# A change to a kernel

A Trainium2 kernel in raw Bass. Each change is traced through the code before it is run; then its result is given, and at the end why.

## The inputs

From the reference program:

~~~python
D_MODEL = 1024
BATCH = 1
SEQ = 256
DEPTH = 2
CTX_LEN = 256
GRID_W = 64
N_BRANCH = 4
BRANCH_W = D_MODEL // 2
RET_HEADS = 4
RET_DH = BRANCH_W // RET_HEADS
RET_CHUNK = 128
SC_KERNEL = 3
CF_KERNEL = 31
ATT_HEADS = 8
ATT_KV_HEADS = 2
ATT_DH = BRANCH_W // ATT_HEADS
ATT_KV_W = ATT_KV_HEADS * ATT_DH
ATT_BLOCK = 128
WINDOW = 128
ROPE_BASE = 10000.0
ROPE_AXIS_FREQS = ATT_DH // 4
EPS = 1e-6
NEG_INF = -1e30
IN_NAMES = ('ret_q', 'ret_k', 'ret_v', 'ret_z',
            'sc_b', 'sc_c', 'sc_x', 'sc_z',
            'cf_glu', 'cf_z',
            'att_q', 'att_k', 'att_v', 'att_z',
            'merge_gates')
IN_SIZES = (BRANCH_W, BRANCH_W, BRANCH_W, BRANCH_W,
            BRANCH_W, BRANCH_W, BRANCH_W, BRANCH_W,
            2 * BRANCH_W, BRANCH_W,
            BRANCH_W, ATT_KV_W, ATT_KV_W, BRANCH_W,
            N_BRANCH * D_MODEL)
IN_TOTAL = sum(IN_SIZES)
N_MIXERS = 2
N_A = (DEPTH + 1) // 2
N_B = DEPTH // 2
D_RNN = D_MODEL
RG_BLOCKS = 4
def setup_inputs(seed=0):
    out = dict(first_inputs(seed))
    for name, value in second_inputs(seed + 1).items():
        if name != "x":
            out[name + "_2"] = value
    return out
def setup_inputs(seed=0):
    import zlib
    import numpy as np
    out = dict(_drawn_inputs(seed))
    spreads = {}
    factors = {'cf_conv_b': 6.894,
     'cf_ln_b': 8.0,
     'att_sink': 8.0,
     'ffn_conv_b_2': 7.082,
     'rg_conv_b_2': 4.303,
     'rg_ba_2': 48.635,
     'rg_bx_2': 22.341,
     'gla_b_alpha_2': 8.0}
    for name, (base, spread) in spreads.items():
        noise = np.random.default_rng([zlib.crc32(name.encode()), seed]).standard_normal(out[name].shape)
        drawn = base * np.exp(spread * noise) if base else spread * noise
        out[name] = jnp.asarray(drawn.astype(out[name].dtype))
    for name, factor in factors.items():
        out[name] = (out[name] * factor).astype(out[name].dtype)
    return out
~~~

## The kernel

This version passes the check below. Parts that the changes do not touch are left out, as marked.

~~~python
from contextlib import ExitStack
import numpy as np
import concourse.bass as bass
from concourse import mybir
F32 = mybir.dt.float32
F32R = mybir.dt.float32r
ACT = mybir.ActivationFunctionType
ALU = mybir.AluOpType
AX_X = mybir.AxisListType.X
P = 128
D = 1024
KT = D // P
S = 256
ST = S // P
BW = 512
BT = BW // P
HEADS = 4
# ... lines 18 to 25 left out
GLA_H = 4
GLA_DK = 128
EPS = 1e-6
LEVELS = (1, 2, 4, 8, 16, 32, 64)
RING = 3
# ... lines 31 to 36 stand in the diff
LATE_IN = 8
ADDED = 6
# ... lines 39 to 51 left out
MOD_SLOTS = 4
MOD_LATER = 2
LATE = 8 * P
# ... lines 55 to 65 left out
    def does(self, *names):
        self.n += 1
        for name in names:
            assert name not in self.now, name
            self.now[name] = self.n
        return self.sem, 1
    def did(self, name):
        if name in self.now:
            return self.sem, self.now[name]
        return self.sem, (self.known[name] if self.known is not None else 1)
def program(nc, io, counts):
    ctx = ExitStack()
    with ctx:
# ... lines 79 to 91 left out
        def used(slab):
# ... lines 93 to 107 left out
        h_hi, h_lo = (h[:, :, 16:16 + 2 * S] for h in h_parts)
# ... lines 109 to 111 left out
        in_hi, in_lo = (both_hi, h_hi), (both_lo, h_lo)
        w_parts = [sbuf(n, PARTS * KT * P, F32R)[:].rearrange("p (u t n) -> p u t n", u=PARTS, t=KT) for n in ("w_hi", "w_lo")]
# ... lines 114 to 135 left out
        gla_a = tables[0:16, at + LATE:at + LATE + 512]
# ... lines 137 to 139 left out
        arena_r = sbuf("arena_r", arena_cols, F32R)
# ... lines 141 to 195 left out
        xc, gel, rr, tt_, ix, a2 = (carve(6168 + 2048 * i, KT, S) for i in range(6))
# ... lines 197 to 212 left out
        act_t = work[0:4]
# ... lines 214 to 248 left out
        def x_half(t, h):
            return xT[:, 4 * t + 2 * h:4 * t + 2 * h + 2, S:2 * S]
        def x_block(t, k):
            return xT[:, 4 * t + k // 2, S + P * (k % 2):S + P * (k % 2) + P]
# ... lines 253 to 258 stand in the diff
            return xT[:, gain_at[tag]:gain_at[tag] + 4, 0:S]
# ... lines 260 to 269 left out
        def x_sums(t):
            return small[:, 14 + 2 * t:16 + 2 * t]
# ... lines 272 to 277 left out
        def two(t):
            return t[:].rearrange("p (a s) -> p a s", a=2)
        def pair_tile(k):
            return dve_t[k // 2][:, S * (k % 2):S * (k % 2) + S]
        def bank(name):
            return psum[bank_at[name] % BANKS]
        stream, w_units, unit_of = [], [], {}
# ... lines 285 to 297 left out
        def split_until(tile):
            i = unit_of[tile]
            u = i
            for v in range(i + 1, min(i + AHEAD + 1, len(w_units))):
                if w_units[v][2] != "rg late" or w_units[i][2] == "rg late":
                    u = v
            return u
# ... lines 305 to 364 left out
        def ffn_slabs(l):
# ... lines 366 to 370 left out
            for c in range(4):
                for k0 in range(0, FT, 8):
                    n = min(8, FT - k0)
                    for j in range(2):
                        unit_of[f"down {l}.{c}.{k0}.{j}"] = len(w_units)
                        w_units.append((len(stream), j, f"ffn {l}"))
# ... lines 377 to 389 stand in the diff
        ffn_slabs(0)
# ... lines 391 to 400 left out
        def side_tiles(l):
# ... lines 402 to 404 left out
            first, mid = (2, (1, 3)) if l == 0 else (2 * BT, (1,))
# ... lines 406 to 423 left out
        def _(pe):
            state_ = dict(bank=0, layer=0)
            def take(name):
                n = slab_of[name]
                pe.wait_ge(*landed(n))
                return slot_of(n)
            def open_bank(name):
                n = state_["bank"]
                state_["bank"] += 1
                bank_at[name] = n
                if n >= BANKS:
                    pe.wait_ge(*emptied(order[n - BANKS]))
                order.append(name)
                return psum[n % BANKS]
            order = []
            def keep_clock(n):
                b = state_["bank"]
                if b >= BANKS:
                    pe.wait_ge(*emptied(order[b - BANKS]))
                for _ in range(n):
                    pe.matmul(psum[b % BANKS][:, 0:S], ones, tables[:, 0:S], start=True, stop=True)
            def tile(name, w, c0, rhs, n, free=None):
# ... lines 446 to 449 left out
                m.then_inc(*tensor.does("filled " + name, *([f"used {free}"] if free else [])))
            def unit(name):
                u = unit_of[name]
                pe.wait_ge(*scalar.did(f"hi {u}"))
                pe.wait_ge(*vector.did(f"lo {u}"))
                return w_hi[u % PARTS], w_lo[u % PARTS], f"used unit {u}"
            def part(h, s0):
                return lambda k, n: h[:, k, s0:s0 + n]
            def tokens(views):
                return lambda k, n: views[state_["layer"]][:, k, 0:n]
            def three_products(out, ws, k, hi, lo, start, stop):
                pe.matmul(out, ws[0][:, k, :], hi, start=start, stop=False)
                pe.matmul(out, ws[0][:, k, :], lo, start=False, stop=False)
                return pe.matmul(out, ws[1][:, k, :], hi, start=False, stop=stop)
            def both_parts(name):
                def ready(k):
                    pe.wait_ge(*scalar.did(f"hi {name}.{k}"))
                    pe.wait_ge(*vector.did(f"lo {name}.{k}"))
                return ready
            def project(name, n, hi=tokens(in_hi), lo=tokens(in_lo), ready=None, tiles=KT):
# ... lines 470 to 475 left out
                else:
# ... lines 477 to 482 left out
                    for k in range(tiles):
                        pe.matmul(out[:, 0:n], w[0][:, k, :], lo(k, n), start=False, stop=False)
                    pe.wait_ge(*vector.did(f"lo {u}"))
# ... lines 486 to 502 stand in the diff
                for t in range(tiles):
                    m = pe.transpose(out[:, P * t:P * t + P], src[:, P * t:P * t + P], ident)
                m.then_inc(*tensor.does("filled turned " + name))
            def shift_rows(i):
# ... lines 507 to 511 left out
                m.then_inc(*tensor.does(f"filled shift row {i}"))
            def shift_cols(i):
                pe.wait_ge(*scalar.did(f"shift row {i}"))
# ... lines 515 to 535 left out
            for l in range(2):
# ... lines 537 to 539 left out
                if l == 0:
                    pe.wait_ge(early_landed, 16)
                    for i in range(6):
                        out = open_bank(f"c row {i}")
                        pe.wait_ge(*vector.did(f"c diag {i}"))
                        pe.matmul(out[:], ones_pp, c_diag[i], start=True, stop=True)\
                            .then_inc(*tensor.does(f"filled c row {i}"))
# ... lines 547 to 556 left out
                todo = first_tiles(l)
# ... lines 558 to 562 left out
                else:
# ... lines 564 to 566 left out
                    late = (lambda k, n: x1_hi[:, k, :]), (lambda k, n: x1_lo[:, k, :])
# ... lines 568 to 734 left out
            def turn_x(i):
# ... lines 736 to 741 left out
                m.then_inc(*tensor.does(f"filled x turned {i}"))
            def gain_rows(tag):
                pe.wait_ge(*scalar.did(f"row diag {tag}"))
                for i in range(2):
# ... lines 746 to 749 left out
                    m.then_inc(*tensor.does(f"filled gain row {tag}.{i}"))
            def norm_turned(name, idle):
                outs = []
                for t in range(ST):
                    keep_clock(idle[t])
                    pe.wait_ge(*vector.did(f"row scale {name}.{t}"))
                    for k in range(KT):
                        if t == 0 and k % 2 == 0:
                            outs.append(open_bank(f"{name} turned {k // 2}"))
                        m = pe.matmul(outs[k // 2][:, S * (k % 2) + P * t:S * (k % 2) + P * t + P], x_block(t, k),
# ... lines 760 to 767 stand in the diff
                        slot = unit_of[names[0]] % PARTS
                        def products(k, t):
                            out = outs[t][:, 0:2 * P].rearrange("p (a n) -> p a n", a=2)
                            rows = slice(P * t, P * t + P)
                            hi, lo = (w[:, slot:slot + 2, k - k0, :] for w in w_parts)
                            pe.matmul(out, part(h_hi, k)[:, rows], hi, start=k == 0, stop=False)
# ... lines 774 to 790 stand in the diff
                                    ready(k)
                                m = products(k, t)
                            done = [f"filled rows {tag}.{c}.{t}"] if last else []
                            if t == ST - 1:
                                done += [u[2] for u in units]
                            if done:
                                m.then_inc(*tensor.does(*done))
            def down_chunks(l):
                return lambda c: [(k0, min(k0 + 8, FT), [f"down {l}.{c}.{k0}.{j}" for j in range(2)]) for k0 in range(0, FT, 8)]
# ... lines 800 to 809 stand in the diff
                rows_out(f"ffn {l}", down_chunks(l), ff_part, both_parts(f"ff {l}"), False)
# ... lines 811 to 815 left out
            late = (lambda k, n: g_hi[:, k, :]), (lambda k, n: g_lo[:, k, :])
            pe.wait_ge(*scalar.did("shift hi n2 0"))
            pe.wait_ge(*vector.did("shift lo n2 0"))
# ... lines 819 to 838 stand in the diff
            gain_rows("rg")
            block_out("rg")
# ... lines 841 to 856 stand in the diff
                out = open_bank(f"alpha {hd}")
# ... lines 858 to 864 stand in the diff
                if n:
# ... lines 866 to 918 left out
        def _(sp):
# ... lines 920 to 932 left out
            def mod_blocks(l, pair, half):
# ... lines 934 to 936 left out
                for m in blocks if half is None else blocks[half_at:] if half else blocks[:half_at]:
                    n = mod_slot_of[m]
                    before = mod_order[n - MOD_SLOTS] if n >= MOD_SLOTS else None
# ... lines 940 to 995 left out
        def _(act):
            def evacuate(name, dst, func=ACT.Copy, also=(), last=True, **kw):
                act.wait_ge(*tensor.did("filled " + name))
                names = list(also) + ([f"emptied {name}"] if last else [])
                src = bank(name)[0:dst.shape[0], 0:int(np.prod(dst.shape[1:]))]
                if len(dst.shape) == 3:
                    src = src.rearrange("p (a b) -> p a b", a=dst.shape[1])
                return nc.scalar.activation(dst, src, func, **kw)\
                    .then_inc(*scalar.does(*names))
# ... lines 1005 to 1029 left out
            def late_evacuate(name, dst, func=ACT.Identity, also=()):
                act.wait_ge(*vector.did("scaled " + name))
                out = bank(name)
                nc.scalar.activation(dst, out[:, 2:LATE_N], func, bias=late_bias(name))\
                    .then_inc(*scalar.does(*also, f"emptied {name}"))
# ... lines 1035 to 1095 left out
            for l in range(2):
# ... lines 1097 to 1282 left out
                if l:
                    for n in range(EARLY_GATES):
                        act.wait_ge(*scalar.did(f"gate raw {l}.{n}"))
                        nc.scalar.activation(early_gate(n), early_gate(n), ACT.Sigmoid).then_inc(*scalar.does(f"gate {l}.{n}"))
# ... lines 1287 to 1314 left out
                else:
                    act.wait_ge(*vector.did("fin_gain"))
                    nc.scalar.activation(fin_root, fin_w2, ACT.Sqrt, bias=eps).then_inc(*scalar.does("fin_root"))
# ... lines 1318 to 1338 left out
            def sum_squares(src, ready, scratch, total, name):
                act.wait_ge(*ready)
                nc.scalar.activation(scratch, src, ACT.Square, accum_out=total).then_inc(*scalar.does(name))
            def row_sum(tag, c, t):
                if c:
                    act.wait_ge(*scalar.did(f"row sum {tag}.{c - 1}.{t}"))
# ... lines 1345 to 1351 stand in the diff
            def root(dst, src, ready, name):
                act.wait_ge(*ready)
                nc.scalar.activation(dst, src, ACT.Sqrt, scale=1.0 / D, bias=eps).then_inc(*scalar.does(name))
            def row_root(tag, t):
                root(row_dev(t), row_total(t), vector.did(f"row total {tag}.{t}"), f"row dev {tag}.{t}")
            def x_root(tag, t):
                root(x_dev(t), x_total(t), vector.did(f"x total {tag}.{t}"), f"x dev {tag}.{t}")
            def gain_diag(tag, n):
                l, q = gain_of[tag]
# ... lines 1361 to 1391 stand in the diff
            def ffn(l):
                fw, fb = param("ff_w", 2, FF_K), param("ff_b", 2)
                m = 0
                for i in range(11):
# ... lines 1396 to 1412 left out
                            .then_inc(*scalar.does(f"gelu {l}.{n}"))
# ... lines 1414 to 1426 stand in the diff
                        split_to(unit_of[f"down {l}.{c}.{k0}.1"])
# ... lines 1428 to 1438 left out
            def ff_high(l, n):
                act.wait_ge(*vector.did(f"ff_act {l}.{n}"))
                nc.scalar.activation(ff_part(h_hi, n), ff_act[:, n, :], ACT.Copy).then_inc(*scalar.does(f"hi ff {l}.{n}"))
            rw, rb = param("rg_w", RG_K), param("rg_b")
            act.wait_ge(*vector.did("xb z"))
            for n in range(KT):
                split_to(min(unit_of["rgx 0"] + PARTS + n, unit_of["rgg 3"]))
                late_evacuate(f"rgx {n}", xb_pad[:, n, RG_K - 1:], also=[f"xb {n}"])
                act.wait_ge(*scalar.did(f"xb {n}"))
                nc.scalar.activation(xc[:, n, :], xb_pad[:, n, 0:S], ACT.Identity, scale=rw[:, 0, n:n + 1],
                                     bias=rb[:, n:n + 1]).then_inc(*scalar.does(f"xc0 {n}"))
# ... lines 1450 to 1487 stand in the diff
            for t in range(ST):
                x_root("fin", t)
            block_rows("rg", "ffg 0.0")
            boundary("rg", "n3 0", "ffg 0.0", "ffn 0")
# ... lines 1492 to 1497 stand in the diff
            for hd in range(GLA_H):
# ... lines 1499 to 1539 left out
                high_tile("gla", gla_o, "gla_y", n)
# ... lines 1541 to 1545 left out
        def _(dve):
            def step(ins, *names):
                ins.then_inc(*vector.does(*names))
            def after(name):
                dve.wait_ge(*vector.did(name))
# ... lines 1551 to 1559 left out
            def normed(name, groups, gain, shift, hi=h_hi, lo=h_lo):
# ... lines 1561 to 1568 left out
                def low(i):
                    dve.wait_ge(*scalar.did(f"hi {name}.{i}"))
                    after(f"normed {name}.{i}")
                    for g in groups:
                        sl = slice(S * g, S * g + S)
                        ins = nc.vector.scalar_tensor_tensor(lo[:, i, sl], dve_t[i % 4][:, sl], shift(i, g),
                                                             hi[:, i, sl].bitcast(F32), ALU.add, ALU.subtract)
                        step(ins, *([f"lo {name}.{i}"] if g == groups[-1] else []))
# ... lines 1577 to 1585 left out
            def late_scale(name):
                filled(name)
                step(nc.vector.tensor_copy(late_bias(name), bank(name)[:, 0:1]))
                out = bank(name)[:, 2:LATE_N]
                step(nc.vector.tensor_tensor(out, out, stat2[:, 0:S], ALU.mult), f"scaled {name}")
# ... lines 1591 to 1606 left out
            def low_part(name, dst, src, hi):
                dve.wait_ge(*scalar.did("hi " + name))
                step(nc.vector.tensor_tensor(dst, src, hi.bitcast(F32), ALU.subtract), "lo " + name)
            def split_for(tile):
                split_to(split_until(tile))
# ... lines 1612 to 1693 left out
            for l in range(2):
# ... lines 1695 to 1910 left out
                for n, (hd, g) in enumerate(units):
# ... lines 1912 to 1917 left out
                        step(nc.vector.scalar_tensor_tensor(stat2[:], table("behind"), log_g[:, l, 0, hd:hd + 1], stat2[:],
                                                            ALU.mult, ALU.add), f"expo {l}.{hd}")
# ... lines 1920 to 1930 left out
                    if n >= 2:
                        dve.wait_ge(*tensor.did("filled ro %d.%d.%d" % (l, *units[n - 2])))
# ... lines 1933 to 1939 left out
                att = [(g, t, q) for g in groups for t in range(BT) for q in range(ST)]
# ... lines 1941 to 1963 left out
                def att_weights(i):
# ... lines 1965 to 1986 left out
                dve.wait_ge(*tensor.did("filled ro %d.%d.%d" % (l, *units[-1])))
# ... lines 1988 to 1997 stand in the diff
                def gate_branch(a, n):
# ... lines 1999 to 2129 left out
            def row_stored(tag, c, t):
                dve.wait_ge(*scalar.did(f"row sum {tag}.{c}.{t}"))
                if c == 0 and t == 0:
                    dve.wait_ge(*scalar.did(f"gain row {tag}.1"))
                step(nc.vector.tensor_tensor(y_rows(t)[:, c, :], bank(f"rows {tag}.{c}.{t}")[:, 0:S],
                                             gain_row(tag)[:, c, :], ALU.mult),
                     f"row stored {tag}.{c}.{t}", f"emptied rows {tag}.{c}.{t}")
            def row_totalled(tag, t):
                dve.wait_ge(*scalar.did(f"row sum {tag}.3.{t}"))
                step(nc.vector.tensor_reduce(row_total(t), row_sums(t), AX_X, ALU.add), f"row total {tag}.{t}")
            def row_inverse(tag, t):
                dve.wait_ge(*scalar.did(f"row dev {tag}.{t}"))
                step(nc.vector.reciprocal(row_inv(t), row_dev(t)), f"row inv {tag}.{t}")
                after(f"row inv {tag}.{t}")
            def x_totalled(tag, t, last):
                dve.wait_ge(*scalar.did(last))
                step(nc.vector.tensor_reduce(x_total(t), x_sums(t), AX_X, ALU.add), f"x total {tag}.{t}")
# ... lines 2147 to 2153 left out
            def x_scaled(tag, name, t):
                x_inverse(tag, t)
                step(nc.vector.tensor_scalar(row_scale(t), ident, x_inv(t), None, ALU.mult), f"row scale {name}.{t}")
            def boundary(tag, name, l, q, first):
                row_totalled(tag, 0)
                row_stored(tag, 3, 0)
# ... lines 2160 to 2175 stand in the diff
                for k in range(KT):
                    filled(f"{name} turned {k // 2}")
# ... lines 2178 to 2193 stand in the diff
                    row_stored(tag, 3, t)
                    row_inverse(tag, t)
                    for h in range(2):
                        part = y_rows(t)[:, 2 * h:2 * h + 2, :]
                        step(nc.vector.scalar_tensor_tensor(part, part, row_inv(t), x_half(t, h), ALU.mult, ALU.add),
                             f"out row {t}.{h}")
            def ffn(l):
# ... lines 2201 to 2203 left out
                for i in range(11):
# ... lines 2205 to 2227 left out
                        step(nc.vector.tensor_tensor(ff_act[:, n, :], act_t[n % 4][:, S:2 * S], dve_t[n % 4][:, S:2 * S],
                                                     ALU.mult), f"ff_act {l}.{n}")
# ... lines 2230 to 2235 stand in the diff
                tag = f"ffn {l}"
                for c in range(4):
# ... lines 2238 to 2251 left out
            dve.wait_ge(*scalar.did("dev n2 0"))
# ... lines 2253 to 2255 left out
            def rg_tap(n, k):
# ... lines 2257 to 2259 left out
                    after(f"xc{k - 1} {n}")
                step(nc.vector.scalar_tensor_tensor(xc[:, n, :], xb_pad[:, n, k:k + S], rw[:, k, n:n + 1], xc[:, n, :],
# ... lines 2262 to 2268 stand in the diff
                    rg_tap(n - 1, 1)
                split_to(min(unit_of["rgx 0"] + PARTS + n, unit_of["rgg 3"]))
                if 0 < n <= KT:
                    rg_tap(n - 1, 2)
            for h in range(2):
# ... lines 2274 to 2318 stand in the diff
            for t in range(ST):
# ... lines 2320 to 2325 left out
            boundary("rg", "n3 0", 0, 2, "ffg 0.0")
# ... lines 2327 to 2338 stand in the diff
                step(nc.vector.tensor_tensor(la[:, hd, :], la[:, hd, :], le[:, hd, :], ALU.subtract), f"lb {hd}")
# ... lines 2340 to 2345 left out
            level_order = [(7 + i) % 8 for i in range(8)]
# ... lines 2347 to 2353 stand in the diff
                ref = g[:, :, 0, s - 1:s].broadcast_to([P, nb, s])
# ... lines 2355 to 2357 left out
            dve.wait_ge(*scalar.did(f"gk {GLA_H - 1}"))
# ... lines 2359 to 2409 left out
def shape_tables():
# ... lines 2411 to 2420 left out
    row, col = (i // 64).astype(np.float32), (i % 64).astype(np.float32)
# ... lines 2422 to 2437 left out
    masks.append(np.eye(P, dtype=bool))
# ... lines 2439 to 2448 left out
    wz = np.asarray(a["gla_w_in_2"])[0][:, 3072:3088].reshape(KT, P, 16).transpose(1, 0, 2).reshape(P, -1)
# ... lines 2450 to 2482 left out
~~~

## The check

Each version is built for the chip and then run in the instruction-level simulator with its race detector on. The run must end, and the outputs must be finite and agree with the reference within bounds. A version can fail by a data race, a semaphore race, a deadlock, NaN or inf, wrong values, a read of memory that it has not written, or a refusal by the build. The simulator fills memory that was never written with NaN and refuses most reads of bytes that still belong to an earlier tile. The race detector takes semaphore waits and drains, with what follows from them, as order. Queue order serves between TensorE's matmuls and transposes, except in the row-tile case below; on another engine it does not order a compute instruction's write after an earlier compute instruction's read, whatever the distance. It also counts as data races, when nothing orders them, two engines on one PSUM bank and 32-partition quadrant, reads included; two matmuls from different row tiles of one tiling mode into one bank and quadrant; and two Pool instructions in which different Q7 cores both read or both write the same 16 partitions, the cores being counted from each operand's start partition. A wait on an engine's compute instruction covers its earlier compute instructions. Most reads of SBUF or PSUM bytes last written under another tensor's name are refused, padding included.

## Change 1, to the kernel above

~~~diff
--- before.py
+++ after.py
@@ -31,6 +31,7 @@
 PARTS = 4
 AHEAD = 3
 GROUP = 3
+BEHIND = 3
 SLAB = 2048
 BANKS = 8
 LATE_N = S + 2
@@ -253,6 +254,7 @@
         def y_rows(t):
             return yT[:, 4 * t:4 * t + 4, :]
         row_diag, fin_row = c2_row, carve(2048, D)
+        z_hi, z_lo = (arena_r[:, c:c + P].rearrange("p (t s) -> p t s", t=KT) for c in (2048, 2048 + P))
         gain_at = {"rg": 0, "ffn 0": 4, "gla": 0, "ffn 1": 4}
         gain_of = {"rg": (0, 1), "ffn 0": (0, 3), "gla": (1, 1), "ffn 1": (1, 3)}
         def gain_row(tag):
@@ -377,13 +379,12 @@
                     stream.append((f"w down {l}.{c}.{k0}", down[:, k0:k0 + n, 256 * c:256 * c + 256], (n, 256)))
         def rg_slab(nm, i):
             split_cols(f"w {nm} {i}", [f"{nm} {2 * i + j}" for j in range(2)], io["rg_w_in_2"][0],
-                       256 * i + (D if nm == "rgx" else 0), "rg" if nm == "rgx" or i < 2 else "rg late")
+                       256 * i + (D if nm == "rgx" else 0), "rg")
         for i in range(4):
             rg_slab("rgx", i)
-        rg_slab("rgg", 0)
         for n in ("a", "x"):
             stream.append((f"w rg{n}", io[f"rg_w{n}_2"][0].rearrange("g (t p) n -> p (g t) n", p=P), (8, 256)))
-        for i in range(1, 4):
+        for i in range(4):
             rg_slab("rgg", i)
         for i in range(4):
             split_cols(f"w rgo {i}", [f"y rg.{2 * i + j}" for j in range(2)], io["rg_w_out_2"][0], 256 * i, "rgo")
@@ -486,17 +487,27 @@
                     for k in range(tiles):
                         m = pe.matmul(out[:, 0:n], w[1][:, k, :], hi(k, n), start=False, stop=k == tiles - 1)
                 m.then_inc(*tensor.does("filled " + name, w[2]))
-            def project_group(names, n, ready, hi=tokens(in_hi), lo=tokens(in_lo), before=None):
-                ws = [unit(name) for name in names]
-                outs = [open_bank(name) for name in names]
+            def project_group(names, n, ready, hi=tokens(in_hi), lo=tokens(in_lo), before=None, behind=0):
+                opened = {}
+                def products(name, k):
+                    if name not in opened:
+                        opened[name] = unit(name), open_bank(name)
+                    w, out = opened[name]
+                    m = three_products(out[:, 0:n], w, k, hi(k, n), lo(k, n), k == 0, k == KT - 1)
+                    if k == KT - 1:
+                        m.then_inc(*tensor.does("filled " + name, w[2]))
+                first, third = (names[:-1], names[-1:]) if behind else (names, [])
                 for k in range(KT):
                     if before:
                         before(k)
                     ready(k)
-                    for name, w, out in zip(names, ws, outs):
-                        m = three_products(out[:, 0:n], w, k, hi(k, n), lo(k, n), k == 0, k == KT - 1)
-                        if k == KT - 1:
-                            m.then_inc(*tensor.does("filled " + name, w[2]))
+                    for name in first:
+                        products(name, k)
+                    for name in third if k >= behind else ():
+                        products(name, k - behind)
+                for k in range(KT - behind, KT):
+                    for name in third:
+                        products(name, k)
             def turn_tokens(name, src, tiles):
                 pe.wait_ge(*scalar.did("rows " + name))
                 out = open_bank("turned " + name)
@@ -760,8 +771,36 @@
                                       row_scale(t), start=True, stop=True)
                         if t and k % 2:
                             m.then_inc(*tensor.does(f"filled {name} turned {k // 2}"))
+            def two_chunks(tag, chunks, part, ready):
+                opened = {}
+                def products(c, k, t):
+                    if c not in opened:
+                        names = chunks(c)[0][2]
+                        units = [unit(name) for name in names]
+                        opened[c] = units, unit_of[names[0]] % PARTS, [open_bank(f"rows {tag}.{c}.{i}") for i in range(ST)]
+                    units, slot, outs = opened[c]
+                    out = outs[t][:, 0:2 * P].rearrange("p (a n) -> p a n", a=2)
+                    rows = slice(P * t, P * t + P)
+                    hi, lo = (w[:, slot:slot + 2, k, :] for w in w_parts)
+                    pe.matmul(out, part(h_hi, k)[:, rows], hi, start=k == 0, stop=False)
+                    pe.matmul(out, part(h_hi, k)[:, rows], lo, start=False, stop=False)
+                    m = pe.matmul(out, part(h_lo, k)[:, rows], hi, start=False, stop=k == KT - 1)
+                    if k == KT - 1:
+                        m.then_inc(*tensor.does(f"filled rows {tag}.{c}.{t}", *([u[2] for u in units] if t == ST - 1 else [])))
+                for k in range(KT):
+                    ready(k)
+                    for t in range(ST):
+                        products(0, k, t)
+                    if k % 2:
+                        for t in range(ST):
+                            products(1, k // 2, t)
+                for t in range(ST):
+                    for k in range(KT // 2, KT):
+                        products(1, k, t)
             def rows_out(tag, chunks, part, ready, by_tile):
-                for c in range(4):
+                if by_tile:
+                    two_chunks(tag, chunks, part, ready)
+                for c in range(2 if by_tile else 0, 4):
                     outs = [open_bank(f"rows {tag}.{c}.{t}") for t in range(ST)]
                     for k0, k1, names in chunks(c):
                         units = [unit(name) for name in names]
@@ -774,17 +813,6 @@
                             pe.matmul(out, part(h_hi, k)[:, rows], lo, start=False, stop=False)
                             return pe.matmul(out, part(h_lo, k)[:, rows], hi, start=False, stop=k == k1 - 1 and k1 == chunks(c)[-1][1])
                         last = k1 == chunks(c)[-1][1]
-                        if c == 0 and by_tile:
-                            for k in range(k0, k1):
-                                ready(k)
-                                for t in range(ST):
-                                    m = products(k, t)
-                                    done = [f"filled rows {tag}.{c}.{t}"] if last and k == k1 - 1 else []
-                                    if k == k1 - 1 and t == ST - 1:
-                                        done += [u[2] for u in units]
-                                    if done:
-                                        m.then_inc(*tensor.does(*done))
-                            continue
                         for t in range(ST):
                             for k in range(k0, k1):
                                 if c == 0 and t == 0:
@@ -800,10 +828,9 @@
             def block_chunks(tag):
                 return lambda c: [(0, KT, [f"y {tag}.{2 * c + j}" for j in range(2)])]
             def ffn(l):
-                norm_turned(f"n3 {l}", (2, 2))
-                keep_clock(2)
+                norm_turned(f"n3 {l}", (2, 0))
                 todo = [f"{nm} {l}.{2 * i + j}" for i in range(11) for nm in ("ffg", "ffv") for j in range(2)]
-                project_group(todo[:GROUP], S, both_parts(f"n3 {l}"))
+                project_group(todo[:GROUP], S, both_parts(f"n3 {l}"), behind=BEHIND)
                 for name in todo[GROUP:]:
                     project(name, S)
                 keep_clock(7)
@@ -819,20 +846,19 @@
             project_group([f"rgx {n}" for n in range(GROUP)], LATE_N, both_parts("x2"), *late, before=last_sum)
             for n in range(GROUP, KT):
                 project(f"rgx {n}", LATE_N, *late)
-            for n in range(2):
-                project(f"rgg {n}", LATE_N, *late)
-            for nm in ("rga", "rgx2"):
-                slab = "w rga" if nm == "rga" else "w rgx"
-                w = take(slab)
-                for n in range(KT):
-                    gblk, j = n // 2, n % 2
-                    out = open_bank(f"{nm} {n}")
-                    for i in range(2):
-                        pe.wait_ge(*vector.did(f"xc {2 * gblk + i}"))
-                        m = pe.matmul(out[:, 0:S], w[:, 2 * gblk + i, P * j:P * j + P], xc[:, 2 * gblk + i, :],
-                                      start=i == 0, stop=i == 1)
-                    m.then_inc(*tensor.does(f"filled {nm} {n}", *([f"used {slab}"] if n == KT - 1 else [])))
-            for n in range(2, KT):
+            for h in range(2):
+                for nm in ("rga", "rgx2"):
+                    slab = "w rga" if nm == "rga" else "w rgx"
+                    w = take(slab)
+                    for n in range(4 * h, 4 * h + 4):
+                        gblk, j = n // 2, n % 2
+                        out = open_bank(f"{nm} {n}")
+                        for i in range(2):
+                            pe.wait_ge(*vector.did(f"xc {2 * gblk + i}"))
+                            m = pe.matmul(out[:, 0:S], w[:, 2 * gblk + i, P * j:P * j + P], xc[:, 2 * gblk + i, :],
+                                          start=i == 0, stop=i == 1)
+                        m.then_inc(*tensor.does(f"filled {nm} {n}", *([f"used {slab}"] if n == KT - 1 else [])))
+            for n in range(KT):
                 project(f"rgg {n}", LATE_N, *late)
             for i in range(4):
                 turn_x(i)
@@ -841,16 +867,19 @@
             gain_rows("ffn 0")
             ffn(0)
             gain_rows("gla")
-            norm_turned("n2 1", (2, 2))
-            keep_clock(2)
-            wz, wa = param("gla_z", KT), gla_a
+            norm_turned("n2 1", (2, 0))
+            wa = gla_a
             z_bank = open_bank("gla z")
+            pe.wait_ge(*scalar.did("z hi"))
+            pe.wait_ge(*vector.did("z lo"))
+            ready = both_parts("n2 1")
             def z_product(k):
-                pe.wait_ge(*vector.did(f"full n2 1.{k}"))
-                m = pe.matmul(z_bank[0:16, 0:S], wz[:, k, :], pair_tile(k), start=k == 0, stop=k == KT - 1)
+                ready(k)
+                m = three_products(z_bank[0:16, 0:S], (z_hi, z_lo), k, in_hi[1][:, k, 0:S], in_lo[1][:, k, 0:S],
+                                   k == 0, k == KT - 1)
                 if k == KT - 1:
                     m.then_inc(*tensor.does("filled gla z"))
-            project_group(["glaq 0", "glaq 1"], S, both_parts("n2 1"), before=z_product)
+            project_group(["glaq 0", "glaq 1", "glaq 2"], S, ready, before=z_product, behind=BEHIND)
             pe.wait_ge(*scalar.did("zT"))
             pe.wait_ge(late_landed, 32)
             for hd in range(GLA_H):
@@ -858,7 +887,7 @@
                 pe.matmul(out[:, 0:S], wa[:, P * hd:P * hd + P], zT[0:16, :], start=True, stop=True)\
                     .then_inc(*tensor.does(f"filled alpha {hd}"))
             for nm in ("q", "k"):
-                for n in range(2 if nm == "q" else 0, GLA_H):
+                for n in range(GROUP if nm == "q" else 0, GLA_H):
                     project(f"gla{nm} {n}", S)
             for n in range(KT):
                 project(f"glav {n}", S)
@@ -1345,7 +1374,7 @@
                 sum_squares(bank(f"rows {tag}.{c}.{t}")[:, 0:S], tensor.did(f"filled rows {tag}.{c}.{t}"),
                             act_t[t][:, 0:S], row_sums(t)[:, c:c + 1], f"row sum {tag}.{c}.{t}")
             def x_sum(tag, t, h):
-                if t:
+                if t and not h:
                     act.wait_ge(*scalar.did(f"x sum {tag}.{t - 1}.{h}"))
                 sum_squares(x_half(t, h), vector.did(f"x {tag}.{t}.{h}"), two(act_t[2 + h]), x_sums(t)[:, h:h + 1],
                             f"x sum {tag}.{t}.{h}")
@@ -1361,31 +1390,29 @@
                 nc.scalar.activation(row_diag[:, P * n:P * n + P], ident, ACT.Identity,
                                      scale=gain2[l][:, q, n:n + 1])\
                     .then_inc(*scalar.does(*([f"row diag {tag}"] if n == KT - 1 else [])))
-            def gain_out(tag):
-                for i in range(2):
-                    evacuate(f"gain row {tag}.{i}", gain_row(tag)[:, 2 * i:2 * i + 2, :], also=[f"gain row {tag}.{i}"])
+            def gain_out(tag, i):
+                evacuate(f"gain row {tag}.{i}", gain_row(tag)[:, 2 * i:2 * i + 2, :], also=[f"gain row {tag}.{i}"])
             def boundary(tag, name, first, gain):
                 row_sum(tag, 3, 0)
                 row_root(tag, 0)
                 x_sum(tag, 0, 0)
                 row_sum(tag, 3, 1)
+                x_root(tag, 0)
                 row_root(tag, 1)
-                x_sum(tag, 0, 1)
-                split_to(unit_of[first] + 2)
-                x_root(tag, 0)
                 x_sum(tag, 1, 0)
                 x_sum(tag, 1, 1)
                 x_root(tag, 1)
-                gain_out(gain)
+                split_to(unit_of[first] + 2)
                 for k in range(KT):
                     act.wait_ge(*vector.did(f"full {name}.{k}"))
                     nc.scalar.activation(h_hi[:, k, 0:S], pair_tile(k), ACT.Copy).then_inc(*scalar.does(f"hi {name}.{k}"))
+                    if k < 2:
+                        gain_out(gain, k)
             def block_rows(tag, first):
-                for c in range(4):
-                    split_to(unit_of[f"y {tag}.{2 * c + 3}"] if c < 3 else unit_of[first] + 1)
-                    if c < 3:
-                        for t in range(ST):
-                            row_sum(tag, c, t)
+                for c in range(3):
+                    split_to(unit_of[f"y {tag}.{2 * c + 5}"] if c < 2 else unit_of[first] + 1)
+                    for t in range(ST):
+                        row_sum(tag, c, t)
             def high_tile(tag, src, ready, n):
                 act.wait_ge(*vector.did(f"{ready} {n}"))
                 nc.scalar.activation(h_hi[:, n, S:2 * S], src[:, n, :], ACT.Copy).then_inc(*scalar.does(f"hi {tag}.{n}"))
@@ -1414,13 +1441,15 @@
                     for n in (2 * i - 2, 2 * i - 1):
                         if 0 <= n < KT:
                             ff_high(l, n)
+                    if l == 0 and i < KT:
+                        gain_diag("gla", i)
+                    if l == 0 and i == KT:
+                        act.wait_ge(*vector.did("x fin.1.1"))
+                        nc.scalar.activation(z_hi, param("gla_z", KT), ACT.Copy).then_inc(*scalar.does("z hi"))
                 warm_sqrt(f"ffn {l}")
                 act.wait_ge(*tensor.did(f"filled ffv {l}.{FT - 1}"))
                 for n in range(KT, FT):
                     ff_high(l, n)
-                if l == 0:
-                    for n in range(KT):
-                        gain_diag("gla", n)
                 tag = f"ffn {l}"
                 for c in range(4):
                     for k0 in range(0, FT, 8):
@@ -1450,38 +1479,38 @@
                 if n == 0:
                     act.wait_ge(*vector.did("gain2 1"))
                 gain_diag("rg", n)
-            def gel_out(n):
-                split_to(split_until(f"rgg {n}"))
-                late_evacuate(f"rgg {n}", gel[:, n, :], ACT.Gelu_apprx_tanh, [f"gel {n}"])
-            for n in range(2):
-                gel_out(n)
-            for n in range(KT):
-                evacuate(f"rga {n}", rr[:, n, :], ACT.Sigmoid, [f"rr {n}"], bias=param("rg_ba")[:, n:n + 1])
-            for n in range(KT):
-                evacuate(f"rgx2 {n}", ix[:, n, :], ACT.Sigmoid, [f"ig {n}"], bias=param("rg_bx")[:, n:n + 1])
+            for h in range(2):
+                for n in range(4 * h, 4 * h + 4):
+                    evacuate(f"rga {n}", rr[:, n, :], ACT.Sigmoid, [f"rr {n}"], bias=param("rg_ba")[:, n:n + 1])
+                for n in range(4 * h, 4 * h + 4):
+                    evacuate(f"rgx2 {n}", ix[:, n, :], ACT.Sigmoid, [f"ig {n}"], bias=param("rg_bx")[:, n:n + 1])
             for h in range(2):
                 act.wait_ge(*vector.did(f"rate {h}"))
                 nc.scalar.activation(four(rr, h), four(tt_, h), ACT.Exp, scale=-1.0).then_inc(*scalar.does(f"a {h}"))
-                split_to(unit_of["rgg 4"] + 2 * h)
                 act.wait_ge(*scalar.did(f"a {h}"))
                 nc.scalar.activation(four(tt_, h), four(tt_, h), ACT.Tanh).then_inc(*scalar.does(f"tanh {h}"))
-                split_to(unit_of["rgg 4"] + 2 * h + 1)
-            split_to(unit_of["y rg.1"])
+            split_to(unit_of["rgg 4"])
             for h in range(2):
                 act.wait_ge(*vector.did(f"one_a2 {h}"))
                 nc.scalar.activation(four(tt_, h), four(tt_, h), ACT.Sqrt).then_inc(*scalar.does(f"mult {h}"))
-            split_to(unit_of["y rg.2"])
-            for n in range(2, KT):
+            split_to(unit_of["rgg 5"])
+            def x_turned(i):
+                t, h = i // 2, i % 2
+                evacuate(f"x turned {i}", x_half(t, h), ACT.Copy, [f"x raw {i}"], last=False)
+                evacuate(f"x turned {i}", two(act_t[i]), ACT.Square, [f"fin sum {i}"], accum_out=x_sums(t)[:, h:h + 1])
+            for n in range(KT):
+                if n:
+                    split_to(min(unit_of["rgg 5"] + n, unit_of["y rg.2"]))
+                if n == KT - 1:
+                    for k in range(4):
+                        high_tile("rg", xc, "rg_y", k)
                 late_evacuate(f"rgg {n}", gel[:, n, :], ACT.Gelu_apprx_tanh, [f"gel {n}"])
-            for n in range(KT):
+            split_to(unit_of["y rg.3"])
+            for n in range(4, KT):
                 high_tile("rg", xc, "rg_y", n)
-                i = n // 2
-                if n % 2:
-                    t, h = i // 2, i % 2
-                    evacuate(f"x turned {i}", two(act_t[i]), ACT.Square, [f"fin sum {i}"], accum_out=x_sums(t)[:, h:h + 1])
-                else:
-                    evacuate(f"x turned {i}", x_half(i // 2, i % 2), ACT.Copy, [f"x raw {i}"], last=False)
-            gain_out("rg")
+                x_turned(n - 4)
+                if n >= 6:
+                    gain_out("rg", n - 6)
             warm_sqrt("rg")
             for n in range(KT):
                 gain_diag("ffn 0", n)
@@ -1492,6 +1521,7 @@
             ffn(0)
             split_to(split_until("glaq 0"))
             evacuate("gla z", zT[0:16, :], also=["zT"])
+            split_to(unit_of["glak 1"])
             for hd in range(GLA_H):
                 evacuate(f"alpha {hd}", le[:, hd, :], ACT.Abs, [f"le {hd}"], last=False,
                          bias=param("gla_b")[:, hd:hd + 1])
@@ -1988,10 +2018,10 @@
                 for i in range(len(att) + 3):
                     if i < len(att):
                         att_max(i)
+                    if 1 <= i <= len(att):
+                        att_weights(i - 1)
                     for name in in_step[i] if i < len(in_step) else ():
                         split_for(name)
-                    if 1 <= i <= len(att):
-                        att_weights(i - 1)
                     if i >= 3:
                         att_store(i - 3)
                 settled()
@@ -2160,16 +2190,19 @@
                 row_inverse(tag, 0)
                 x_added(tag, 0, 0)
                 x_added(tag, 0, 1)
+                after(f"x {tag}.0.1")
+                step(nc.vector.tensor_tensor_reduce(two(act_t[3]), x_half(0, 1), x_half(0, 1), 1.0, 0.0, ALU.mult, ALU.add,
+                                                    x_sums(0)[:, 1:2]), f"x sum {tag}.0.1")
                 row_totalled(tag, 1)
+                after(f"x sum {tag}.0.1")
+                x_totalled(tag, 0, f"x sum {tag}.0.0")
                 row_stored(tag, 3, 1)
-                x_totalled(tag, 0, f"x sum {tag}.0.1")
                 row_inverse(tag, 1)
                 x_added(tag, 1, 0)
+                x_scaled(tag, name, 0)
                 x_added(tag, 1, 1)
-                x_scaled(tag, name, 0)
                 x_totalled(tag, 1, f"x sum {tag}.1.1")
                 x_scaled(tag, name, 1)
-                split_to(unit_of[first] + 2)
                 gain, shift = gain2[l][:, q, :], mod2[l][:, 12 * q:12 * q + KT]
                 def low(k):
                     low_part(f"{name}.{k}", h_lo[:, k, 0:S], pair_tile(k), h_hi[:, k, 0:S])
@@ -2178,16 +2211,16 @@
                     step(nc.vector.tensor_scalar(pair_tile(k), bank(f"{name} turned {k // 2}")[:, S * (k % 2):S * (k % 2) + S],
                                                  gain[:, k:k + 1], shift[:, k:k + 1], ALU.mult, ALU.add),
                          f"full {name}.{k}", *([f"emptied {name} turned {k // 2}"] if k % 2 else []))
-                    if k > 1:
-                        low(k - 2)
-                low(KT - 2)
+                    if k:
+                        low(k - 1)
+                    if k == 2:
+                        split_to(unit_of[first] + 2)
                 low(KT - 1)
             def block_rows(tag, first):
-                for c in range(4):
-                    split_to(unit_of[f"y {tag}.{2 * c + 3}"] if c < 3 else unit_of[first] + 1)
-                    if c < 3:
-                        for t in range(ST):
-                            row_stored(tag, c, t)
+                for c in range(3):
+                    split_to(unit_of[f"y {tag}.{2 * c + 5}"] if c < 2 else unit_of[first] + 1)
+                    for t in range(ST):
+                        row_stored(tag, c, t)
             def row_norm(tag):
                 for t in range(ST):
                     row_totalled(tag, t)
@@ -2230,6 +2263,9 @@
                     for n in (2 * i - 2, 2 * i - 1):
                         if 0 <= n < KT:
                             low_part(f"ff {l}.{n}", ff_part(h_lo, n), ff_act[:, n, :], ff_part(h_hi, n))
+                    if l == 0 and i == KT + 1:
+                        dve.wait_ge(*scalar.did("z hi"))
+                        step(nc.vector.tensor_tensor(z_lo, param("gla_z", KT), z_hi.bitcast(F32), ALU.subtract), "z lo")
                 split_to(unit_of[f"down {l}.0.0.1"])
                 for n in range(KT, FT):
                     low_part(f"ff {l}.{n}", ff_part(h_lo, n), ff_act[:, n, :], ff_part(h_hi, n))
@@ -2262,7 +2298,8 @@
                                                     ALU.mult, ALU.add),
                      f"xc{k} {n}", *([f"xc {n}"] if k == RG_K - 1 else []))
             for n in range(KT + 2):
-                late_scale(f"rgx {n}" if n < KT else f"rgg {n - KT}")
+                if n < KT:
+                    late_scale(f"rgx {n}")
                 if n > 1:
                     rg_tap(n - 2, 3)
                 if 0 < n <= KT:
@@ -2274,45 +2311,46 @@
                 dve.wait_ge(*scalar.did(f"rr {4 * h + 3}"))
                 step(nc.vector.tensor_tensor(four(tt_, h), four(rr, h), bcast(lam8[:, 4 * h:4 * h + 4], S), ALU.mult),
                      f"rate {h}")
-            for h in range(2):
                 dve.wait_ge(*scalar.did(f"ig {4 * h + 3}"))
                 step(nc.vector.tensor_tensor(four(ix, h), four(ix, h), four(xc, h), ALU.mult), f"ix {h}")
             for h in range(2):
                 dve.wait_ge(*scalar.did(f"a {h}"))
                 step(nc.vector.tensor_tensor(four(a2, h), four(rr, h), four(rr, h), ALU.mult), f"a2 {h}")
-                split_to(unit_of["rgg 4"] + 2 * h)
-                late_scale(f"rgg {2 + h}")
                 dve.wait_ge(*scalar.did(f"tanh {h}"))
                 after(f"a2 {h}")
                 step(nc.vector.scalar_tensor_tensor(four(tt_, h), four(a2, h), 1.0, four(tt_, h), ALU.add, ALU.mult),
                      f"one_a2 {h}")
-                split_to(unit_of["rgg 4"] + 2 * h + 1)
-            late_scale("rgg 4")
-            split_to(unit_of["y rg.0"])
-            late_scale("rgg 5")
+            late_scale("rgg 0")
+            split_to(unit_of["rgg 4"])
             for h in range(2):
                 dve.wait_ge(*scalar.did(f"mult {h}"))
                 after(f"ix {h}")
                 step(nc.vector.tensor_tensor(four(ix, h), four(ix, h), four(tt_, h), ALU.mult), f"u_rg {h}")
-            split_to(unit_of["y rg.1"])
-            late_scale("rgg 6")
+            late_scale("rgg 1")
             dve.wait_ge(*tensor.did(f"filled rgx2 {KT - 1}"))
-            for n in range(KT + 2):
+            def rg_low(k):
+                low_part(f"rg.{k}", h_lo[:, k, S:2 * S], xc[:, k, :], h_hi[:, k, S:2 * S])
+            for n in range(KT + 1):
+                if n == 5:
+                    for k in range(3):
+                        rg_low(k)
+                if n + 2 < KT:
+                    late_scale(f"rgg {n + 2}")
+                if n < 6:
+                    split_to(unit_of["rgg 5"] + n)
                 if n < KT:
                     after(f"u_rg {n // 4}")
                     step(nc.vector.tensor_tensor_scan(a2[:, n, :], rr[:, n, :], ix[:, n, :], 0.0, ALU.mult, ALU.add), f"hs {n}")
-                if n == 0:
-                    late_scale("rgg 7")
-                if 0 < n <= KT:
+                if n:
                     k = n - 1
                     after(f"hs {k}")
                     dve.wait_ge(*scalar.did(f"gel {k}"))
                     step(nc.vector.tensor_tensor(xc[:, k, :], a2[:, k, :], gel[:, k, :], ALU.mult), f"rg_y {k}")
-                if n == 1:
-                    split_to(unit_of["y rg.2"])
-                if n > 1:
-                    k = n - 2
-                    low_part(f"rg.{k}", h_lo[:, k, S:2 * S], xc[:, k, :], h_hi[:, k, S:2 * S])
+                if n >= 6:
+                    rg_low(n - 3)
+            split_to(unit_of["y rg.3"])
+            for k in range(6, KT):
+                rg_low(k)
             dve.wait_ge(fin_landed, 16)
             for t in range(ST):
                 x_totalled("fin", t, f"fin sum {2 * t + 1}")
@@ -2327,12 +2365,13 @@
             ffn(0)
             settled()
             step(nc.vector.memset(scan_one, 1.0), "scan_one")
-            split_for("glaq 0")
+            split_to(unit_of["glak 0"])
             for hd in range(GLA_H):
                 name = f"alpha {hd}"
                 dve.wait_ge(*scalar.did(f"le {hd}"))
                 step(nc.vector.tensor_scalar(la[:, hd, :], bank(name)[:, 0:S], param("gla_b")[:, hd:hd + 1], 0.0,
                                              ALU.add, ALU.min), f"la {hd}", "emptied " + name)
+            split_to(unit_of["glak 1"])
             for hd in range(GLA_H):
                 dve.wait_ge(*scalar.did(f"le3 {hd}"))
                 after(f"la {hd}")
@@ -2347,7 +2386,7 @@
             def halves(ap, s):
                 return ap.rearrange("p (b two s) -> p b two s", two=2, s=s)
             for n, i in enumerate(level_order):
-                split_to(unit_of["glaq 0"] + 3 + n)
+                split_to(unit_of["glaq 0"] + 5 + n)
                 s = half_of[i]
                 g, d = halves(flat, s), halves(lv[:, i, :], s)
                 nb = g.shape[1]
~~~

### Trace

1. Hunks, in order.
- `BEHIND = 3` is added. `z_hi`/`z_lo` take `arena_r` columns 2048–2175 and 2176–2303.
- The stream order becomes `w rgx 0..3`, `w rga`, `w rgx`, `w rgg 0..3`. The group "rg late" goes.
- `project_group` gains lazy opening and a lagging last tile. `two_chunks` interleaves row chunks 0 and 1.
- TensorE: `keep_clock` counts change. rga/rgx2 run by halves before all of rgg. The z product uses three products, and `glaq 2` joins the group.
- ScalarE: `x_sum`, `gain_out`, `boundary`, `block_rows`, the early `gain_diag("gla")`, `z hi`, and the rg order change.
- VectorE: x sum 0.1 moves here. Splits move, `z lo` is added, the rg loops are reordered, and the attention split moves.

2. Can the `z_hi` write hit live bytes? `fin_row = carve(2048, D)` names the same column numbers. ScalarE waits on `vector.did("x fin.1.1")` before writing. VectorE then waits on "z hi", and TensorE waits on both "z hi" and "z lo". The sizes are 8 x 16 = 128 columns each, adjacent and without overlap. Other users of those columns lie in left-out lines. The written names and the read names agree.

3. Is the z product legal? `z_hi[:, k, :]` is 128 x 16 and the moving operand is 128 x 256, both F32R, with output in `z_bank[0:16, 0:S]`. `start` falls on k = 0 of the first product only. `ready(k)` replaces the full-tile wait, and the operands are now exactly the hi and lo parts.

4. Does the lagging tile block on a bank? Around `ffn(0)` the banks opened are eight rows, two gain rows, four turned, then f0, f1, f2. f2 reuses gain row 0's bank and opens at k = 3. ScalarE empties gain row 0 right after hi 0. For gla, z takes rows 3.0's bank, q0 takes rows 3.1's, q1 takes gain row 0's at k = 0, and q2 takes gain row 1's at k = 3. ScalarE's hi tiles do not wait for q1, so both gain rows get emptied. VectorE splits `first + 2` after k = 2, and its normalised tiles depend on the turned banks, from k = 2 also on ScalarE's earlier hi tiles, and from k = 3 on that split. No cycle arises there.

5. `two_chunks`: chunk 0 holds two of the four slots and chunk 1 the other two. Chunk 0 uses k = 0..7. Chunk 1 uses k = 0..3 at odd k, then 4..7 for each t. Every bank sees one start and one stop. Both engines split to `y rg.3` beforehand, and the chunk 2 units wait for the chunk 0 units to be used.

6. VectorE now writes `act_t[3]` and `x_sums(0)[:, 1:2]`. Does ScalarE's x sum 1.1 race with it? That instruction waits for `x {tag}.1.1`, a later VectorE instruction, and a wait covers earlier ones. `x_totalled` of t = 0 has `after(f"x sum {tag}.0.1")` plus the wait on scalar 0.0. Earlier ScalarE writes to `act_t[3]` are covered by VectorE's wait on row sum 3.0.

7. `gain_diag("gla", i)` overwrites `row_diag` during the ffn loop. TensorE's last read was for gain row ffn 0.1, and `gain_out` waited for that fill. This closes.

8. The moved stream: do the slabs still arrive when the splits ask? Number `w rgx 3` as s. Before the change, rgg 0 was s+1, `w rga` s+2, `w rgx` s+3, rgg 1 s+4 and rgg 2 s+5. With `RING = 3`, slab s+4 needs s+1 (rgg 0) released by its splits, and s+5 needs `w rga` released by TensorE. That matches the old code: `i < 2` is "rg", `i >= 2` is "rg late", `split_until` does not run ahead into late units, and the tap loops cap at `unit_of["rgg 3"]`, the last unit of slab rgg 1.

9. After the change `w rga` is s+1, `w rgx` s+2, rgg 0 s+3 and rgg 1 s+4. Slab rgg 1 (units rgg 2 and rgg 3) now takes the slot of `w rga`. TensorE releases that slab only by `[f"used {slab}"] if n == KT - 1`, on rga 7. rga 7 waits for `xc 6` and `xc 7`.

10. Run VectorE's tap loop. Its split is `split_to(min(unit_of["rgx 0"] + PARTS + n, unit_of["rgg 3"]))`, unchanged. rgx tiles are units 0..7 and rgg tiles 8..15, counted from rgx 0.
- n = 0 splits unit 4; n = 3 splits unit 7.
- n = 4 splits rgg 0; n = 5 splits rgg 1, slab s+3, in the slot of rgx 3 (units 6 and 7, already split).
- n = 6 splits rgg 2, slab s+4, whose load needs "used w rga".
- `xc 7` comes from `rg_tap(7, 3)` at n = 9, which VectorE has not reached.

11. ScalarE is in the same place. At n = 6 its `split_to` stands before `late_evacuate("rgx 6", ...)`, so `xb 6`, `xb 7` and their `xc0` never appear. TensorE fills rga 0..3 and rgx2 0..3 at most, then stops at rga 6 or earlier for want of xc 6 and xc 7. The cycle is: split rgg 2 → landing of slab rgg 1 → used w rga → rga 7 → xc 7 → the loop that is splitting.

12. Is a ring of three certain here? `slot_of`, `landed` and the slab loads are left out, and `ADDED = 6` might name further slots. The old "rg late" boundary and the cap at rgg 3 both fall exactly where a ring of three puts them. A larger ring would leave that restriction less purpose. This stays an inference.

13. The later rg loop, in brief: VectorE at n = 5 waits for hi rg.0, which ScalarE makes at its n = 7 after gel 6. rgg 6 is scaled at VectorE n = 4, and units rgg 6 and rgg 7 are split at n = 1 and 2. This does not block. rgg banks reuse rga 4..7 and rgx2 4..7, all emptied before.

14. At `split_to(unit_of["glak 1"])`, ScalarE needs glaq 1 used. That group ends before TensorE waits for zT, and zT is evacuated first.

15. Weighing: races, operands and banks close on the printed lines. The one fault found is the slab order against the unchanged split cap, and with a three-slot ring it stops every schedule. The forecast is a deadlock, with doubt left by the unseen slot rule.

Verdict before the run: it deadlocks (chance of passing: 36 in 100).

### Result

The version deadlocked.

~~~text
DeadlockException: Deadlock detected!
simulate(): machine quiescent with 5 timeline(s) still parked — deadlock:
  Core 0: ACT waits for SP, SP waits for PE, PE waits for ACT.
  Core 0: ACT is stuck at I-15826 (EventSemaphore, just before kernel.py:1043): slab_landed1 (Sem104) is 704 and must be >= 720. SP I-13625 (DMACopy, kernel.py:1008) would add 16, but SP is stuck at it; 30 more instructions would add to it.
  Core 0: SP is stuck at I-13625 (DMACopy, kernel.py:1008): tensor_done (Sem100) is 492 and must be >= 498. PE I-7620 (Matmult, kernel.py:858) would add 1, but comes 2 instructions after I-7617, where PE is stuck; 246 more instructions would add to it.
  Core 0: PE is stuck at I-7617 (EventSemaphore, just before kernel.py:858): scalar_done (Sem102) is 794 and must be >= 796. ACT I-15827 (Activation, kernel.py:1043) would add 1, but comes 1 instruction after I-15826, where ACT is stuck; 605 more instructions would add to it.
  Core 0: PL is stuck at I-22752 (EventSemaphore): barrier_Pool_Activation_PE_DVE_SP_gather (Sem96) is 0 and must be >= 4. ACT I-22743 (Drain, just after kernel.py:1383) would add 1, but comes 958 instructions after I-15826, where ACT is stuck; 3 more instructions would add to it.
  Core 0: DVE is stuck at I-20890 (EventSemaphore, just before kernel.py:1633): scalar_done (Sem102) is 794 and must be >= 795. ACT I-15827 (Activation, kernel.py:1043) would add 1, but comes 1 instruction after I-15826, where ACT is stuck; 605 more instructions would add to it.
~~~

## Trying a fix

Steps 9 to 11 hold: ScalarE waits for 720 before splitting `rgg 2`; SP's 498 is `rga 7`, six fills past 492; TensorE's 796 empties `rgx 6`. Both tap loops must stop at `rgg 1`; the later `split_to(unit_of["rgg 4"])` takes the rest.

~~~diff
--- before.py
+++ after.py
@@ -1472,5 +1472,5 @@
             act.wait_ge(*vector.did("xb z"))
             for n in range(KT):
-                split_to(min(unit_of["rgx 0"] + PARTS + n, unit_of["rgg 3"]))
+                split_to(min(unit_of["rgx 0"] + PARTS + n, unit_of["rgg 1"]))
                 late_evacuate(f"rgx {n}", xb_pad[:, n, RG_K - 1:], also=[f"xb {n}"])
                 act.wait_ge(*scalar.did(f"xb {n}"))
@@ -2305,5 +2305,5 @@
                 if 0 < n <= KT:
                     rg_tap(n - 1, 1)
-                split_to(min(unit_of["rgx 0"] + PARTS + n, unit_of["rgg 3"]))
+                split_to(min(unit_of["rgx 0"] + PARTS + n, unit_of["rgg 1"]))
                 if 0 < n <= KT:
                     rg_tap(n - 1, 2)
~~~

With the cap at `rgg 1`, the tap loops need no slab behind `w rga`. `rga 7` and `rgx2 7` then release both slots before `rgg 2` to `rgg 4` are split, and `rgg 0` frees the part buffer for `rgg 4`. Later bank and unit waits also close on the printed lines. The remaining risk is a second fault hidden in the unreached feed-forward or gla part, where splits moved and left-out lines matter. Passing is likely. Chance of passing: 70 in 100.

The patched version passed the check.

The run confirms that capping both loops at `rgg 1` cures the deadlock; no run tested either cap alone, and the patched version was not run on a chip. Two phrases before that run are false. "Steps 9 to 11 hold" is true of step 11 only in part, as the hindsight below shows. The other is that the loops "need no slab behind `w rga`". They still need slab `w rgg 0`, two places later, but it takes the slot of `w rgx 3`. Given up is splitting `rgg 2` and `rgg 3` during the tap loops.

## Why change 1 failed

The rule is the code's: a ring slot is refilled only after its last reader, so an engine may not wait there for a slab whose slot's reader needs that engine's later output. Before the change slab `w rgg 0` lay in front of `w rga`, and slab `w rgg 1` reused its place, which splits alone release. A chip would hang too: the debugging guide of the Trainium skill names unsatisfiable semaphore waits as a cause (not run).

The trace in hindsight. The deciding steps were 8 to 11. Step 11 is partly false: "stops at rga 6 or earlier for want of xc 6 and xc 7". TensorE stopped at rgx2 2, on the emptying of rgx 6's bank, so only rga 0 to 3 and rgx2 0 and 1 were filled. For want of xc alone it would have stopped at rga 4, since `xc 5` appears only at VectorE's n = 7. Step 10's path through xc 7 is a true dependency, not the first one met. Step 12 inferred the ring of three from the old cap and the "rg late" boundary, because the slot rule stands in left-out lines; the count that SP awaits, which recounts to rga 7, supports it. Steps 2 to 7, 13 and 14 found no fault, and the patched version, which keeps those lines, passed.

To carry over. When slabs of a ring are reordered, recount for every split or load which slab its slot held before and where that slab's last reader stands, and check that this reader does not need something the splitting engine produces only afterwards, bank evacuations included.
